# A change to a kernel

A Trainium2 kernel in Tile. Each change is traced through the code before it is run; then its result is given, and at the end why.

## The inputs

From the reference program:

~~~python
D_MODEL = 1024
BATCH = 1
SEQ = 1024
DEPTH = 1
PLE_DIM = 256
MIX_WIDTH = D_MODEL
ATTN_WIDTH = MIX_WIDTH // 2
SGU_WIDTH = MIX_WIDTH - ATTN_WIDTH
HEAD_DIM = 64
N_ATTN_HEADS = ATTN_WIDTH // HEAD_DIM
N_SGU_GROUPS = 4
SGU_GROUP_DIM = SGU_WIDTH // N_SGU_GROUPS
SGU_CHUNK = 128
DILATION_PAIRS = ((128, 1), (512, 4), (2048, 16))
QBLK = 128
D_FF = ((8 * D_MODEL + 3 * 256 - 1) // (3 * 256)) * 256
PROJ_COLS = 3 * ATTN_WIDTH + 2 * SGU_WIDTH
EPS = 1e-6
NEG = -1e30
kernel_name = "hybrid_dilated_attn_gmlp_block"
_drawn_inputs = setup_inputs
def setup_inputs(seed: int = 0) -> dict:
    key = jax.random.key(seed)
    ks = jax.random.split(key, 20)
    f32 = jnp.float32
    def nrm(k, shape, scale):
        return jax.random.normal(k, shape, f32) * scale
    def gain(k, shape):
        return 1.0 + 0.05 * jax.random.normal(k, shape, f32)
    L = DEPTH
    return {
        "x": jax.random.normal(ks[0], (BATCH, SEQ, D_MODEL), f32),
        "p": jax.random.normal(ks[1], (DEPTH, BATCH, SEQ, PLE_DIM), f32),
        "ln_pre_mix": gain(ks[2], (L, D_MODEL)),
        "w_in": nrm(ks[3], (L, D_MODEL, PROJ_COLS), D_MODEL ** -0.5),
        "sgu_ln_g": gain(ks[4], (L, SGU_GROUP_DIM)),
        "sgu_ln_b": nrm(ks[5], (L, SGU_GROUP_DIM), 0.02),
        "w_spatial": nrm(ks[6], (L, N_SGU_GROUPS, SGU_CHUNK, SGU_CHUNK), SGU_CHUNK ** -0.5),
        "b_spatial": gain(ks[7], (L, N_SGU_GROUPS, SGU_CHUNK)),
        "attn_out_norm": gain(ks[8], (L, ATTN_WIDTH)),
        "sgu_out_norm": gain(ks[9], (L, SGU_WIDTH)),
        "w_out": nrm(ks[10], (L, MIX_WIDTH, D_MODEL), MIX_WIDTH ** -0.5),
        "ln_post_mix": gain(ks[11], (L, D_MODEL)),
        "ln_pre_ffn": gain(ks[12], (L, D_MODEL)),
        "w_gate_up": nrm(ks[13], (L, D_MODEL, 2 * D_FF), D_MODEL ** -0.5),
        "w_down": nrm(ks[14], (L, D_FF, D_MODEL), D_FF ** -0.5),
        "ln_post_ffn": gain(ks[15], (L, D_MODEL)),
        "w_pe_gate": nrm(ks[16], (L, D_MODEL, D_MODEL), D_MODEL ** -0.5),
        "b_pe_gate": nrm(ks[17], (L, D_MODEL), 0.02),
        "w_pe_proj": nrm(ks[18], (L, PLE_DIM, D_MODEL), PLE_DIM ** -0.5),
    }
def setup_inputs(seed=0):
    import zlib
    import numpy as np
    out = dict(_drawn_inputs(seed))
    spreads = {}
    factors = {'sgu_ln_g': 15.116, 'sgu_ln_b': 30.38, 'b_pe_gate': 29.152, 'b_spatial': 4.555}
    for name, (base, spread) in spreads.items():
        noise = np.random.default_rng([zlib.crc32(name.encode()), seed]).standard_normal(out[name].shape)
        drawn = base * np.exp(spread * noise) if base else spread * noise
        out[name] = __import__('jax').numpy.asarray(drawn.astype(out[name].dtype))
    for name, factor in factors.items():
        out[name] = (out[name] * factor).astype(out[name].dtype)
    return out
~~~

## The kernel

This version passes the check below. Lines that stand in the diff are not repeated here, as marked.

~~~python
# ... lines 1 to 3 stand in the diff
import concourse.tile as tile
from concourse import mybir
from concourse._compat import with_exitstack
F32 = mybir.dt.float32
F32R = mybir.dt.float32r
AF = mybir.ActivationFunctionType
ALU = mybir.AluOpType
PSUM = bass.MemoryType.PSUM
P = 128
S = 1024
D = 1024
NT = S // P
KT = D // P
H = 8
HD = 64
AW = 512
FF = 2816
PLE = 256
# ... lines 22 to 36 stand in the diff
        uid[0] += 1
        return f"{s}_{uid[0]}"
    def B(dt=F32, shape=(P, 2048)):
        return blk.tile(list(shape), dt, tag="b", name=nm("b"))
    def M(dt=F32, shape=(P, 1024)):
# ... lines 42 to 54 stand in the diff
        nc.vector.tensor_tensor(out=lo, in0=x, in1=f32(hi), op=ALU.subtract)
    def rows(w, k0, nk, c0, ncol):
        return w[k0 * P : (k0 + nk) * P, c0 : c0 + ncol].rearrange("(k p) n -> p k n", p=P)
    w_in, w_out, w_gu, w_dn = (a[n][0] for n in ("w_in", "w_out", "w_gate_up", "w_down"))
    w_pg, w_pp = a["w_pe_gate"][0], a["w_pe_proj"][0]
    def piece_a(w, c0, kk):
        return (4, [(rows(w, 4 * kk, 4, c0, 512), slice(0, 512))])
    def piece_2(w, c0, c1):
# ... lines 63 to 74 stand in the diff
        if g > 0:
# ... lines 76 to 105 stand in the diff
        nc.sync.dma_start(tile_ap, src.partition_broadcast(P))
    def rstd_from(ssq, n, count):
        r = T1(n)
        nc.gpsimd.tensor_scalar(
            out=r, in0=ssq, scalar1=1.0 / count, scalar2=EPS, op0=ALU.mult, op1=ALU.add
        )
        r2 = T1(n)
        nc.gpsimd.tensor_tensor(out=r2, in0=r, in1=mhalf[:, :n], op=ALU.pow)
        return r2
    def sumsq(x, junk):
        acc = T1()
        nc.scalar.activation(junk, x, AF.Square, accum_out=acc)
        return acc
    def norm_apply(dst, x, rstd, g):
        nc.vector.scalar_tensor_tensor(
            out=dst, in0=x, scalar=rstd, in1=g, op0=ALU.mult, op1=ALU.mult
        )
    def transpose_split(src, dst):
        for kk in range(src.shape[1] // 512):
            ps = PB((P, 4, P))
# ... lines 126 to 131 stand in the diff
    def mm3(ps, l, r, first, last):
# ... lines 133 to 214 stand in the diff
                op0=ALU.subtract, op1=ALU.mult,
# ... lines 216 to 494 stand in the diff
    dist = row + (S - P) - col
    count = sum(
# ... lines 497 to 506 stand in the diff
        'w_down', 'ln_post_ffn', 'w_pe_gate', 'b_pe_gate', 'w_pe_proj']
def kernel(**inputs):
    import concourse.bacc as bacc
    from concourse.bass_utils import run_bass_kernel_spmd
    nc = bacc.Bacc("TRN2", target_bir_lowering=False, num_devices=1, dynamic_dma_scratch_size=1024)
    arrays, aps = {}, {}
    given = {n: np.ascontiguousarray(inputs[n]) for n in _INS}
    given.update(shape_constants())
    for name, v in given.items():
        arrays[f"in_{name}"] = v
        aps[name] = nc.dram_tensor(f"in_{name}", v.shape, mybir.dt.from_np(v.dtype), kind="ExternalInput").ap()
    out = nc.dram_tensor("out_0", (1, S, D), F32, kind="ExternalOutput").ap()
    with tile.TileContext(nc) as tc:
        hybrid_block(tc, aps, out)
    r = run_bass_kernel_spmd(nc, [arrays], core_ids=[0])
    return r.results[0]["out_0"]
~~~

## The check

Each version is built for the chip and then run in the instruction-level simulator with its race detector on. The run must end, and the outputs must be finite and agree with the reference within bounds. A version can fail by a data race, a semaphore race, a deadlock, NaN or inf, wrong values, a read of memory that it has not written, or a refusal by the build. The simulator fills memory that was never written with NaN and refuses most reads of bytes that still belong to an earlier tile. Tile gives a tile its slot at its first write; tiles of one tag take their slots in the order in which the code first writes them, while other ready work may be reordered; a deadlock over slots is found when the kernel is built. The race detector takes semaphore waits and drains, with what follows from them, as order. Queue order serves between TensorE's matmuls and transposes, except in the row-tile case below; on another engine it does not order a compute instruction's write after an earlier compute instruction's read, whatever the distance. It also counts as data races, when nothing orders them, two engines on one PSUM bank and 32-partition quadrant, reads included; two matmuls from different row tiles of one tiling mode into one bank and quadrant; and two Pool instructions in which different Q7 cores both read or both write the same 16 partitions, the cores being counted from each operand's start partition. A wait on an engine's compute instruction covers its earlier compute instructions. Most reads of SBUF or PSUM bytes last written under another tensor's name are refused, padding included.

## Change 1, to the kernel above

~~~diff
--- before.py
+++ after.py
@@ -1,3 +1,4 @@
+import heapq
 from contextlib import ExitStack
 import numpy as np
 import concourse.bass as bass
@@ -22,15 +23,35 @@
 EPS = 1e-6
 NEG = -1e30
 DILATIONS = ((128, 1), (512, 4), (2048, 16))
+class Weave:
+    def __init__(self):
+        self.now, self.seq, self.heap = 0.0, 0, []
+    def add(self, us):
+        self.now += us
+    def go(self, gen, after=0.0):
+        self.seq += 1
+        heapq.heappush(self.heap, (self.now + after, self.seq, gen))
+    def pump(self):
+        while self.heap and self.heap[0][0] <= self.now:
+            _, _, gen = heapq.heappop(self.heap)
+            wait = next(gen, None)
+            if wait is not None:
+                self.go(gen, wait)
+    def tick(self, us):
+        self.now += us
+        self.pump()
+    def need(self, ready):
+        while not ready():
+            self.now = max(self.now, self.heap[0][0])
+            self.pump()
 @with_exitstack
 def hybrid_block(ctx: ExitStack, tc, a, out):
     nc = tc.nc
-    blk = ctx.enter_context(tc.tile_pool(name="blk", bufs=21))
-    mid = ctx.enter_context(tc.tile_pool(name="mid", bufs=6))
-    sml = ctx.enter_context(tc.tile_pool(name="sml", bufs=4))
-    gpool = ctx.enter_context(tc.tile_pool(name="gpool", bufs=3))
+    blk = ctx.enter_context(tc.tile_pool(name="blk", bufs=18))
+    mid = ctx.enter_context(tc.tile_pool(name="mid", bufs=13))
+    sml = ctx.enter_context(tc.tile_pool(name="sml", bufs=9))
     cst = ctx.enter_context(tc.tile_pool(name="cst", bufs=1))
-    tiny = ctx.enter_context(tc.tile_pool(name="tiny", bufs=8))
+    tiny = ctx.enter_context(tc.tile_pool(name="tiny", bufs=24))
     psp = ctx.enter_context(tc.tile_pool(name="psp", bufs=8, space=PSUM))
     uid = [0]
     def nm(s):
@@ -42,13 +63,11 @@
         return mid.tile(list(shape), dt, tag="m", name=nm("m"))
     def SM(dt=F32, shape=(P, 512)):
         return sml.tile(list(shape), dt, tag="s", name=nm("s"))
-    def G(src):
-        g = gpool.tile([P, 1024], F32, tag="g", name=nm("g"))
-        return g
     def PB(shape=(P, 512)):
         return psp.tile(list(shape), F32, tag="p", name=nm("p"))
     def T1(n=1):
         return tiny.tile([P, 8], F32, tag="t", name=nm("t"))[:, :n]
+    W = Weave()
     def f32(ap):
         return ap.bitcast(F32)
     def split_lo(lo, x, hi):
@@ -63,12 +82,12 @@
         return (8, [(rows(w, 0, 8, c0, P), slice(0, P)), (rows(w, 0, 8, c1, P), slice(P, 2 * P))])
     def piece_r(w, k0):
         return (2, [(rows(w, k0, 2, 0, 1024), slice(0, 1024))])
+    NG = FF // P // 2
     pieces = []
-    for c0 in (2048, 1536, 1024):
+    for c0 in (1024, 2048, 1536):
         pieces += [piece_a(w_in, c0, kk) for kk in range(2)]
     pieces += [piece_2(w_in, p * P, AW + p * P) for p in range(4)]
-    pieces += [piece_a(w_out, nh * 512, kk) for nh in range(2) for kk in range(2)]
-    NG = FF // P // 2
+    pieces += [piece_a(w_out, nh * 512, kk) for kk in (1, 0) for nh in range(2)]
     for g in range(NG + 1):
         if g < NG:
             pieces += [piece_2(w_gu, n * P, FF + n * P) for n in (2 * g, 2 * g + 1)]
@@ -76,30 +95,41 @@
             pieces.append(piece_r(w_dn, 2 * (g - 1)))
     pieces.append(piece_r(w_pp, 0))
     pieces += [piece_a(w_pg, nh * 512, kk) for nh in range(2) for kk in range(2)]
-    ready = []
-    nextp = [0]
-    def load_piece():
-        k, parts = pieces[nextp[0]]
-        nextp[0] += 1
-        w = 2048 // k
-        raw, hi, lo = B(), B(F32R), B(F32R)
-        rv = raw.rearrange("p (k n) -> p k n", k=k)
-        for src, cols in parts:
-            nc.sync.dma_start(rv[:, :, cols], src)
-        for c in range(2):
-            cs = slice(1024 * c, 1024 * (c + 1))
-            nc.scalar.copy(hi[:, cs], raw[:, cs])
-            split_lo(lo[:, cs], raw[:, cs], hi[:, cs])
-        ready.append(tuple(t.rearrange("p (k n) -> p k n", k=k) for t in (hi, lo)))
-    def ahead(n):
-        while nextp[0] < len(pieces) and len(ready) < n:
-            load_piece()
-    def take(n=1, look=2):
-        ahead(n + look)
-        got = [ready.pop(0) for _ in range(n)]
-        return got if n > 1 else got[0]
+    class Stream:
+        def __init__(self):
+            self.loaded, self.taken, self.ready = 0, 0, {}
+        def load(self, delay=8.0):
+            i = self.loaded
+            self.loaded += 1
+            k, parts = pieces[i]
+            raw = B()
+            rv = raw.rearrange("p (k n) -> p k n", k=k)
+            for src, cols in parts:
+                nc.sync.dma_start(rv[:, :, cols], src)
+            W.go(self.split(i, raw, k), delay)
+        def split(self, i, raw, k):
+            hi, lo = B(F32R), B(F32R)
+            for c in range(4):
+                cs = slice(512 * c, 512 * (c + 1))
+                nc.scalar.copy(hi[:, cs], raw[:, cs])
+                split_lo(lo[:, cs], raw[:, cs], hi[:, cs])
+                if c < 3:
+                    yield 1.0
+            self.ready[i] = tuple(t.rearrange("p (k n) -> p k n", k=k) for t in (hi, lo))
+        def ahead(self, n, delay=8.0):
+            while self.loaded < min(len(pieces), self.taken + n):
+                self.load(delay)
+        def take(self, n=1, look=1):
+            self.ahead(n + look)
+            got = []
+            for _ in range(n):
+                W.need(lambda: self.taken in self.ready)
+                got.append(self.ready.pop(self.taken))
+                self.taken += 1
+            return got if n > 1 else got[0]
+    stream = Stream()
     ident = cst.tile([P, P], F32, name="ident")
-    stat = cst.tile([P, 64], F32, name="stat")
+    fold = cst.tile([P, HD], F32, name="fold")
     mhalf = cst.tile([P, 8], F32, name="mhalf")
     nc.vector.memset(mhalf, -0.5)
     def bcast(tile_ap, src):
@@ -126,6 +156,7 @@
             for j in range(4):
                 c = (4 * kk + j) * P
                 nc.tensor.transpose(ps[:, j, :], src[:, c : c + P], ident)
+            W.add(0.43)
             hi, lo = dst(kk)
             nc.scalar.copy(hi, ps)
             split_lo(lo, ps, hi)
@@ -133,82 +164,114 @@
         nc.tensor.matmul(ps, l[0], r[0], start=first, stop=False)
         nc.tensor.matmul(ps, l[0], r[1], start=False, stop=False)
         nc.tensor.matmul(ps, l[1], r[0], start=False, stop=last)
+    def gemm(ps, terms):
+        for i, (l, r) in enumerate(terms):
+            mm3(ps, l, r, i == 0, i == len(terms) - 1)
+            W.add(0.648)
+            if i % 4 == 3 and i < len(terms) - 1:
+                W.pump()
     class Feat:
         def __init__(self):
-            self.t = {}
+            self.t, self.done = {}, set()
         def tiles(self, half, kk):
             if (half, kk) not in self.t:
                 self.t[half, kk] = tuple(B(F32R, (P, 4, 512)) for _ in range(2))
             return self.t[half, kk]
-        def dst(self, t):
+        def fill(self, t, src):
             c = (t % 4) * P
-            return lambda kk: tuple(x[:, :, c : c + P] for x in self.tiles(t // 4, kk))
+            transpose_split(src, lambda kk: tuple(x[:, :, c : c + P] for x in self.tiles(t // 4, kk)))
+            self.done.add(t)
+        def need(self, *ts):
+            W.need(lambda: all(t in self.done for t in ts))
         def tok(self, t, k):
             c = (t % 4) * P
             return tuple(x[:, k % 4, c : c + P] for x in self.tiles(t // 4, k // 4))
         def wide(self, half, k):
             return tuple(x[:, k % 4, :] for x in self.tiles(half, k // 4))
+    def tok_terms(feat, t, wp):
+        return [
+            (feat.tok(t, k), (wp[k // 4][0][:, k % 4, :], wp[k // 4][1][:, k % 4, :]))
+            for k in range(KT)
+        ]
+    def feat_terms(feat, half, wp, c):
+        return [((wp[0][:, k, c], wp[1][:, k, c]), feat.wide(half, k)) for k in range(KT)]
     x = a["x"][0]
-    g_pre = G(None)
-    nc.sync.dma_start(ident, a["c_ident"])
-    bcast(g_pre, a["ln_pre_mix"][0])
     aT = Feat()
-    def x_tile(t):
-        xt = M()
-        nc.sync.dma_start(xt, x[t * P : (t + 1) * P, :])
+    g_pre = M()
+    xts = {}
+    def x_load(t):
+        xts[t] = M()
+        nc.sync.dma_start(xts[t], x[t * P : (t + 1) * P, :])
+    def x_chain(t):
+        xt = xts.pop(t)
         xn = M()
         rstd = rstd_from(sumsq(xt, xn), 1, D)
         norm_apply(xn, xt, rstd, g_pre)
-        transpose_split(xn, aT.dst(t))
+        yield 3.0
+        aT.fill(t, xn)
+    x_load(0)
+    nc.sync.dma_start(ident, a["c_ident"])
+    bcast(g_pre, a["ln_pre_mix"][0])
+    stream.load(3.0)
+    x_load(1)
+    stream.load(6.0)
+    for t in range(2, 5):
+        x_load(t)
+    for t in range(NT):
+        if t < 5:
+            W.go(x_chain(t), 0.0 if t < 2 else 4.0 * (t - 1))
     lng = cst.tile([P, P], F32, name="lng")
     lnb = cst.tile([P, P], F32, name="lnb")
     bsp = cst.tile([P, 4], F32, name="bsp")
     wsp = cst.tile([P, 4, P], F32, name="wsp")
     wmT = cst.tile([P, 4, P], F32, name="wmT")
+    brow = cst.tile([4, P], F32, name="brow")
+    nc.sync.dma_start(fold, a["c_fold"])
+    bcast(lng, a["sgu_ln_g"][0])
+    bcast(lnb, a["sgu_ln_b"][0])
+    nc.sync.dma_start(brow, a["b_spatial"][0])
+    nc.sync.dma_start(wsp, a["w_spatial"][0].rearrange("g i j -> i g j"))
     def spatial_weights():
-        bcast(lng, a["sgu_ln_g"][0])
-        bcast(lnb, a["sgu_ln_b"][0])
-        nc.sync.dma_start(bsp, a["b_spatial"][0].rearrange("g i -> i g"))
-        nc.sync.dma_start(wsp, a["w_spatial"][0].rearrange("g i j -> i g j"))
         for g in range(4):
             nc.gpsimd.affine_select(
                 out=wsp[:, g, :], in_=wsp[:, g, :], compare_op=ALU.is_ge, fill=0.0,
                 base=0, pattern=[[-1, P]], channel_multiplier=1,
             )
+        yield 4.0
         ps = PB((P, 4, P))
         for g in range(4):
             nc.tensor.transpose(ps[:, g, :], wsp[:, g, :], ident)
         nc.vector.tensor_copy(wmT, ps)
-    def gemm_tok(ps, feat, t, wp, n0=0, n1=512):
-        for k in range(KT):
-            hi, lo = wp[k // 4]
-            mm3(ps, feat.tok(t, k), (hi[:, k % 4, n0:n1], lo[:, k % 4, n0:n1]), k == 0, k == KT - 1)
-    zn = [None, None]
-    us = [None, None]
-    x_tile(0)
-    ahead(1)
-    x_tile(1)
-    ahead(2)
-    wz = take(2, 0)
-    spatial_weights()
+        pb = PB()[:, :4]
+        nc.tensor.transpose(pb, brow, ident[:4, :4])
+        nc.vector.tensor_copy(bsp, pb)
+        W.add(0.5)
+    W.go(spatial_weights(), 20.0)
+    vd = tc.dram_tile([S, AW], F32, name="vd")
+    sgud = tc.dram_tile([S, AW], F32, name="sgud")
+    wv = stream.take(2, 1)
     for t in range(NT):
-        if t + 2 < NT:
-            x_tile(t + 2)
-        if t == 4:
-            ahead(1)
-        if t % 4 == 0:
-            zn[t // 4] = B(F32, (P, 4, 4, P))
-        z = zn[t // 4][:, t % 4]
+        aT.need(t)
+        if t + 5 < NT:
+            x_load(t + 5)
+            W.go(x_chain(t + 5), 8.0)
         ps = PB()
-        gemm_tok(ps, aT, t, wz)
-        nc.scalar.activation(z.rearrange("p g c -> p (g c)"), ps, AF.Gelu_apprx_tanh)
-        st = SM(F32, (P, 4, 8))
-        for g in range(4):
-            nc.vector.bn_stats(st[:, g, :6], z[:, g, :])
+        gemm(ps, tok_terms(aT, t, wv))
+        v = SM()
+        nc.scalar.copy(v, ps)
+        nc.sync.dma_start(vd[t * P : (t + 1) * P, :], v)
+        if t >= 3:
+            stream.ahead(2 + (t - 3) // 2)
+        W.pump()
+    def z_chain(t, z):
+        st = T1(8), T1(8), T1(8), T1(8)
         mv = T1(8).rearrange("p (g c) -> p g c", c=2)
         for g in range(4):
-            nc.vector.bn_aggr(mv[:, g, :], st[:, g, :6])
+            nc.vector.bn_stats(st[g][:, :6], z[:, g, :])
+        for g in range(4):
+            nc.vector.bn_aggr(mv[:, g, :], st[g][:, :6])
         rs = rstd_from(mv[:, :, 1], 4, 1.0)
+        yield 2.0
         for g in range(4):
             nc.vector.tensor_scalar(
                 out=z[:, g, :], in0=z[:, g, :], scalar1=mv[:, g, 0:1], scalar2=rs[:, g : g + 1],
@@ -216,279 +279,374 @@
             )
         nc.vector.tensor_tensor(out=z, in0=z, in1=lng.unsqueeze(1).to_broadcast([P, 4, P]), op=ALU.mult)
         nc.vector.tensor_tensor(out=z, in0=z, in1=lnb.unsqueeze(1).to_broadcast([P, 4, P]), op=ALU.add)
-    wu = take(2, 1)
+    def mix_chain(t, z, u):
+        ps = PB((P, 4, P))
+        for g in range(4):
+            nc.tensor.matmul(ps[:, g, :], wmT[:, g, :], z[:, g, :], start=True, stop=True)
+        W.add(0.9)
+        for g in range(4):
+            ug = u[:, g * P : (g + 1) * P]
+            nc.vector.scalar_tensor_tensor(
+                out=ug, in0=ps[:, g, :], scalar=bsp[:, g : g + 1], in1=ug, op0=ALU.add, op1=ALU.mult
+            )
+        nc.sync.dma_start(sgud[t * P : (t + 1) * P, :], u)
+        return
+        yield
+    wz = stream.take(2, 2)
+    wu = stream.take(2, 1)
     for t in range(NT):
-        if t % 4 == 0:
-            us[t // 4] = B(F32, (P, 4, 512))
+        z = SM(F32, (P, 4, P))
         ps = PB()
-        gemm_tok(ps, aT, t, wu)
-        nc.scalar.activation(us[t // 4][:, t % 4, :], ps, AF.Gelu_apprx_tanh)
-    wv = take(2, 1)
-    vs = [None, None]
-    for t in range(NT):
-        if t % 4 == 0:
-            vs[t // 4] = B(F32, (P, 4, 512))
+        gemm(ps, tok_terms(aT, t, wz))
+        nc.scalar.activation(z.rearrange("p g c -> p (g c)"), ps, AF.Gelu_apprx_tanh)
+        W.go(z_chain(t, z), 0.5)
         ps = PB()
-        gemm_tok(ps, aT, t, wv)
-        nc.scalar.copy(vs[t // 4][:, t % 4, :], ps)
-    for half in range(2):
-        for g in range(4):
-            ps = PB((P, 4, P))
-            nc.tensor.matmul(ps, wmT[:, g, :], zn[half][:, :, g, :], start=True, stop=True)
-            ug = us[half][:, :, g * P : (g + 1) * P]
-            nc.vector.scalar_tensor_tensor(
-                out=ug, in0=ps, scalar=bsp[:, g : g + 1], in1=ug, op0=ALU.add, op1=ALU.mult
+        u = SM()
+        gemm(ps, tok_terms(aT, t, wu))
+        nc.scalar.activation(u, ps, AF.Gelu_apprx_tanh)
+        W.go(mix_chain(t, z, u), 3.0)
+        W.pump()
+    qk = {}
+    def project_qk(pr):
+        wp = stream.take(1, 1 if pr < 3 else 2)
+        hi, lo = B(F32R, (P, 2, 1024)), B(F32R, (P, 2, 1024))
+        for half in range(2):
+            cs = slice(half * 512, (half + 1) * 512)
+            for n in range(2):
+                ps = PB()
+                gemm(ps, feat_terms(aT, half, wp, slice(n * P, (n + 1) * P)))
+                sc = HD**-0.5 if n == 0 else 1.0
+                nc.scalar.mul(hi[:, n, cs], ps, sc)
+                nc.vector.scalar_tensor_tensor(
+                    out=lo[:, n, cs], in0=ps, scalar=sc, in1=f32(hi[:, n, cs]),
+                    op0=ALU.mult, op1=ALU.subtract,
+                )
+                W.pump()
+        qk[pr] = (hi, lo)
+    att = [B(F32, (P, 4, AW)) for _ in range(2)]
+    den = cst.tile([P, H, NT], F32, name="den")
+    rden = cst.tile([P, H, NT], F32, name="rden")
+    nc.vector.memset(den, 0.0)
+    units_left = {t: 4 for t in range(4)}
+    after_block = {}
+    pairs_out = {}
+    def unit(pr, hh, Pq, vhl, bias):
+        h = 2 * pr + hh
+        qh, ql = qk[pr]
+        r = slice(hh * HD, (hh + 1) * HD)
+        es = []
+        for i in (2 * Pq, 2 * Pq + 1):
+            n = P * (i + 1)
+            e = M()
+            qs = slice(i * P, (i + 1) * P)
+            prev = None
+            for c0 in range(0, n, 512):
+                c1 = min(n, c0 + 512)
+                ps = PB()[:, : c1 - c0]
+                nc.tensor.matmul(ps, qh[r, 0, qs], qh[r, 1, c0:c1], start=True, stop=False)
+                nc.tensor.matmul(ps, qh[r, 0, qs], ql[r, 1, c0:c1], start=False, stop=False)
+                nc.tensor.matmul(ps, ql[r, 0, qs], qh[r, 1, c0:c1], start=False, stop=True)
+                W.add(3 * max(0.1, 0.216 * (c1 - c0) / 512))
+                m = T1()
+                o = (7 - i) * P
+                nc.vector.tensor_tensor_reduce(
+                    out=e[:, c0:c1], in0=ps, in1=bias[:, o + c0 : o + c1], scale=-1.0,
+                    scalar=3.0e38 if prev is None else prev, op0=ALU.add, op1=ALU.min, accum_out=m,
+                )
+                prev = m
+            nc.scalar.activation(
+                e[:, :n], e[:, :n], AF.Exp, bias=prev, scale=-1.0, accum_out=den[:, h, i : i + 1]
             )
-    qk = []
-    for pr in range(4):
-        hi, lo = take(1, 2 if pr < 2 else 1)
-        t = B(F32, (P, 2, 1024))
-        qk.append(t)
-        for n in range(2):
-            for half in range(2):
-                ps = PB()
-                for k in range(KT):
-                    c = slice(n * P, (n + 1) * P)
-                    mm3(ps, (hi[:, k, c], lo[:, k, c]), aT.wide(half, k), k == 0, k == KT - 1)
-                nc.scalar.mul(t[:, n, half * 512 : (half + 1) * 512], ps, HD**-0.5 if n == 0 else 1.0)
-    dist, logc = G(None), G(None)
-    nc.sync.dma_start(dist, a["c_dist"])
-    nc.sync.dma_start(logc, a["c_logc"])
-    den = cst.tile([P, NT, H, 2], F32, name="den")
-    nc.vector.memset(den, 0.0)
-    att = [B(F32, (P, 4, 512)) for _ in range(2)]
-    for pr in range(4):
-        qh, ql = B(F32R, (P, 2, 1024)), B(F32R, (P, 2, 1024))
-        for n in range(2):
-            nc.scalar.copy(qh[:, n], qk[pr][:, n])
-            split_lo(ql[:, n], qk[pr][:, n], qh[:, n])
-        vhl, bias = [], []
-        for hh in range(2):
-            h = 2 * pr + hh
-            v = M(F32R, (P, 8, P))
-            for half in range(2):
-                src = vs[half][:, :, h * HD : (h + 1) * HD]
-                hi = v[:, 4 * half : 4 * half + 4, 0:HD]
-                nc.scalar.copy(hi, src)
-                split_lo(v[:, 4 * half : 4 * half + 4, HD:], src, hi)
-            vhl.append(v)
-            b = M()
-            nc.vector.scalar_tensor_tensor(
-                out=b, in0=dist, scalar=-(2.0 ** -(h + 1)), in1=logc, op0=ALU.mult, op1=ALU.add
+            es.append(e)
+            yield 0.3
+        yield 3.0
+        nj = 2 * Pq + 2
+        po = PB()[:, :256]
+        todo = []
+        def av():
+            b, eh, el = todo.pop(0)
+            for jj in range(2):
+                j = 2 * b + jj
+                lone = j == nj - 1
+                for s, ee in ((0, eh), (1, el)):
+                    nc.tensor.matmul(
+                        po[:, P:] if lone else po, vhl[:, j, :],
+                        ee[:, jj, :P] if lone else ee[:, jj, :],
+                        start=(j == 0 and s == 0), stop=(lone and s == 1),
+                    )
+                    W.add(0.107)
+        for b in range(nj // 2):
+            ps = PB((P, 2, 256))
+            for jj in range(2):
+                j = 2 * b + jj
+                lone = j == nj - 1
+                for ii in range(1 if lone else 0, 2):
+                    c = (ii if not lone else 0) * P
+                    nc.tensor.transpose(ps[:, jj, c : c + P], es[ii][:, j * P : (j + 1) * P], ident)
+            W.add(0.4)
+            w = 512 if b < nj // 2 - 1 else 384
+            fl = lambda z: z.rearrange("p a b -> p (a b)")[:, :w]
+            eh, el = SM(F32R, (P, 2, 256)), SM(F32R, (P, 2, 256))
+            nc.scalar.copy(fl(eh), fl(ps))
+            split_lo(fl(el), fl(ps), fl(eh))
+            todo.append((b, eh, el))
+            yield 0.8
+            if len(todo) > 1:
+                av()
+        yield 1.0
+        av()
+        oT = M()[:, :256]
+        nc.scalar.copy(oT, po)
+        yield 1.0
+        if (pr, Pq) not in pairs_out:
+            pairs_out[pr, Pq] = PB((P, 2, 2, HD))
+        pt = pairs_out[pr, Pq]
+        for ii in range(2):
+            nc.tensor.matmul(pt[:, ii, hh, :], oT[:, ii * P : (ii + 1) * P], fold, start=True, stop=True)
+        W.add(0.3)
+        t0 = 2 * Pq
+        nc.vector.reciprocal(rden[:, h, t0 : t0 + 2], den[:, h, t0 : t0 + 2])
+        dst = att[t0 // 4][:, t0 % 4 : t0 % 4 + 2, h * HD : (h + 1) * HD]
+        nc.vector.tensor_tensor(
+            out=dst, in0=pt[:, :, hh, :],
+            in1=rden[:, h, t0 : t0 + 2].unsqueeze(2).to_broadcast([P, 2, HD]), op=ALU.mult,
+        )
+        done_units.add((pr, hh, Pq))
+        if h == H - 1:
+            after_block[Pq]()
+    done_units = set()
+    def attention(ratio):
+        for pr in range(4):
+            while pr not in qk:
+                yield 1.0
+            v = M(F32, (P, 8, P))
+            nc.sync.dma_start(
+                v, vd[:, pr * P : (pr + 1) * P].rearrange("(j p) c -> p j c", p=P)
             )
-            bias.append(b)
-        for Pq in range(4):
-            oT = SM(F32, (P, 2, 256))
+            biases, vhls = [], []
             for hh in range(2):
-                h = 2 * pr + hh
-                r = slice(hh * HD, (hh + 1) * HD)
-                es = []
-                for i in (2 * Pq, 2 * Pq + 1):
-                    n = P * (i + 1)
-                    e = M()
-                    qs = slice(i * P, (i + 1) * P)
-                    prev = None
-                    for c0 in range(0, n, 512):
-                        c1 = min(n, c0 + 512)
-                        ps = PB()[:, : c1 - c0]
-                        nc.tensor.matmul(ps, qh[r, 0, qs], qh[r, 1, c0:c1], start=True, stop=False)
-                        nc.tensor.matmul(ps, qh[r, 0, qs], ql[r, 1, c0:c1], start=False, stop=False)
-                        nc.tensor.matmul(ps, ql[r, 0, qs], qh[r, 1, c0:c1], start=False, stop=True)
-                        m = T1()
-                        o = (7 - i) * P
-                        nc.vector.tensor_tensor_reduce(
-                            out=e[:, c0:c1], in0=ps, in1=bias[hh][:, o + c0 : o + c1], scale=-1.0,
-                            scalar=3.0e38 if prev is None else prev, op0=ALU.add, op1=ALU.min, accum_out=m,
-                        )
-                        prev = m
-                    nc.scalar.activation(
-                        e[:, :n], e[:, :n], AF.Exp, bias=prev, scale=-1.0, accum_out=den[:, i, h, 0:1]
-                    )
-                    es.append(e)
-                nj = 2 * Pq + 2
-                eh, el = B(F32R, (P, 8, 256)), B(F32R, (P, 8, 256))
-                for b in range(nj // 2):
-                    ps = PB((P, 2, 256))
-                    for jj in range(2):
-                        j = 2 * b + jj
-                        lone = j == nj - 1
-                        for ii in range(1 if lone else 0, 2):
-                            c = (ii if not lone else 0) * P
-                            nc.tensor.transpose(ps[:, jj, c : c + P], es[ii][:, j * P : (j + 1) * P], ident)
-                    w = 512 if b < nj // 2 - 1 else 384
-                    fl = lambda z: z.rearrange("p a b -> p (a b)")[:, :w]
-                    dh, dl = eh[:, 2 * b : 2 * b + 2, :], el[:, 2 * b : 2 * b + 2, :]
-                    nc.scalar.copy(fl(dh), fl(ps))
-                    split_lo(fl(dl), fl(ps), fl(dh))
-                po = PB()[:, :256]
-                for j in range(nj):
-                    lone = j == nj - 1
-                    for s, ee in ((0, eh), (1, el)):
-                        nc.tensor.matmul(
-                            po[:, P:] if lone else po, vhl[hh][:, j, :],
-                            ee[:, j, :P] if lone else ee[:, j, :],
-                            start=(j == 0 and s == 0), stop=(lone and s == 1),
-                        )
-                nc.scalar.copy(oT[:, hh, :], po)
-            pt = PB((P, 2, 2, P))
+                b = M()
+                nc.sync.dma_start(b, a["c_bias"][2 * pr + hh])
+                biases.append(b)
+            yield 5.0
             for hh in range(2):
-                for ii in range(2):
-                    nc.tensor.transpose(pt[:, hh, ii, :], oT[:, hh, ii * P : (ii + 1) * P], ident)
-            tmp = SM(F32, (P, 512))[:, :256].rearrange("p (h i c) -> p h i c", h=2, i=2)
-            nc.scalar.copy(tmp, pt[:, :, :, HD:])
-            t0 = 2 * Pq
-            dst = att[t0 // 4][:, t0 % 4 : t0 % 4 + 2, 2 * pr * HD : (2 * pr + 2) * HD]
-            dst = dst.rearrange("p i (h c) -> p h i c", h=2)
-            nc.vector.tensor_tensor(out=dst, in0=pt[:, :, :, :HD], in1=tmp, op=ALU.add)
-    g_out, g_post, g_ffn = G(None), G(None), G(None)
+                vhl = M(F32R, (P, 8, P))
+                src = v[:, :, hh * HD : (hh + 1) * HD]
+                nc.scalar.copy(vhl[:, :, 0:HD], src)
+                split_lo(vhl[:, :, HD:], src, vhl[:, :, 0:HD])
+                vhls.append(vhl)
+            for Pq in range(4):
+                for hh in range(2):
+                    W.go(unit(pr, hh, Pq, vhls[hh], biases[hh]))
+                    yield ratio * (0.9 + 1.35 * Pq)
+    project_qk(0)
+    W.go(attention(1.8))
+    for pr in range(1, 4):
+        project_qk(pr)
+    g_out, g_post, g_ffn = M(), M(), M()
     bcast(g_out[:, :AW], a["attn_out_norm"][0])
     bcast(g_out[:, AW:], a["sgu_out_norm"][0])
+    h1d = tc.dram_tile([S, D], F32, name="h1d")
+    fT = Feat()
+    gs, ga = {}, {}
+    def group_chain(t, v, c, dst):
+        xn = SM()
+        rstd = rstd_from(sumsq(v, xn), 1, AW)
+        norm_apply(xn, v, rstd, g_out[:, c])
+        yield 3.0
+        hl = M(F32R, (P, 2, 4, P))
+        transpose_split(xn, lambda kk: (hl[:, 0], hl[:, 1]))
+        dst[t] = hl
+    def sgu_chain(t):
+        u = SM()
+        nc.sync.dma_start(u, sgud[t * P : (t + 1) * P, :])
+        yield 4.0
+        yield from group_chain(t, u, slice(AW, D), gs)
+    def half_terms(hl, wp):
+        return [((hl[:, 0, k], hl[:, 1, k]), (wp[0][:, k, :], wp[1][:, k, :])) for k in range(4)]
+    def attn_done(Pq):
+        def run():
+            for t in (2 * Pq, 2 * Pq + 1):
+                W.go(group_chain(t, att[t // 4][:, t % 4, :], slice(0, AW), ga), 0.5 + (t % 2))
+        return run
+    for Pq in range(4):
+        after_block[Pq] = attn_done(Pq)
+    W.go(sgu_chain(0))
+    W.go(sgu_chain(1))
+    part = [B(F32, (P, 2, D)) for _ in range(4)]
+    ws = stream.take(2, 1)
+    for t in range(NT):
+        W.need(lambda: t in gs)
+        if t + 2 < NT:
+            W.go(sgu_chain(t + 2))
+        hl = gs.pop(t)
+        for nh in range(2):
+            ps = PB()
+            gemm(ps, half_terms(hl, ws[nh]))
+            nc.scalar.copy(part[t // 2][:, t % 2, nh * 512 : (nh + 1) * 512], ps)
+            W.pump()
     bcast(g_post, a["ln_post_mix"][0])
     bcast(g_ffn, a["ln_pre_ffn"][0])
-    rden = cst.tile([P, NT, H], F32, name="rden")
-    h1d = tc.dram_tile([S, D], F32, name="h1d")
-    fT = Feat()
-    wo = take(4, 0)
-    gt = {}
-    def groups(t):
-        nc.vector.reciprocal(rden[:, t], den[:, t, :, 0])
-        av = att[t // 4][:, t % 4, :].rearrange("p (h c) -> p h c", h=H)
-        nc.vector.tensor_tensor(
-            out=av, in0=av, in1=rden[:, t].unsqueeze(2).to_broadcast([P, H, HD]), op=ALU.mult
-        )
-        src = M()
-        for i, v in enumerate((att[t // 4][:, t % 4, :], us[t // 4][:, t % 4, :])):
-            c = slice(i * AW, (i + 1) * AW)
-            rstd = rstd_from(sumsq(v, src[:, c]), 1, AW)
-            norm_apply(src[:, c], v, rstd, g_out[:, c])
-        gh, gl = M(F32R, (P, 8, P)), M(F32R, (P, 8, P))
-        transpose_split(src, lambda kk: (gh[:, 4 * kk : 4 * kk + 4], gl[:, 4 * kk : 4 * kk + 4]))
-        gt[t] = (gh, gl)
-    def project(t):
-        gh, gl = gt.pop(t)
+    def h_chain(t, xt):
+        m = part[t // 2][:, t % 2, :]
+        f = M()
+        rstd = rstd_from(sumsq(m, f), 1, D)
+        norm_apply(m, m, rstd, g_post)
+        nc.vector.tensor_tensor(out=m, in0=m, in1=xt, op=ALU.add)
+        nc.sync.dma_start(h1d[t * P : (t + 1) * P, :], m)
+        yield 3.0
+        rstd = rstd_from(sumsq(m, f), 1, D)
+        norm_apply(f, m, rstd, g_ffn)
+        yield 3.5
+        fT.fill(t, f)
+    wa = stream.take(2, 1)
+    for t in range(NT):
+        W.need(lambda: t in ga)
+        hl = ga.pop(t)
         xt = M()
         nc.sync.dma_start(xt, x[t * P : (t + 1) * P, :])
-        pss = []
-        h1 = M()
-        acc = T1(2)
         for nh in range(2):
             ps = PB()
-            for k in range(KT):
-                hi, lo = wo[2 * nh + k // 4]
-                mm3(ps, (gh[:, k], gl[:, k]), (hi[:, k % 4], lo[:, k % 4]), k == 0, k == KT - 1)
-            nc.scalar.activation(
-                h1[:, nh * 512 : (nh + 1) * 512], ps, AF.Square, accum_out=acc[:, nh : nh + 1]
-            )
-            pss.append(ps)
-        ssq = T1()
-        nc.gpsimd.tensor_tensor(out=ssq, in0=acc[:, 0:1], in1=acc[:, 1:2], op=ALU.add)
-        rstd = rstd_from(ssq, 1, D)
-        for nh in range(2):
-            c = slice(nh * 512, (nh + 1) * 512)
-            norm_apply(h1[:, c], pss[nh], rstd, g_post[:, c])
-        nc.vector.tensor_tensor(out=h1, in0=h1, in1=xt, op=ALU.add)
-        nc.sync.dma_start(h1d[t * P : (t + 1) * P, :], h1)
-        f = xt
-        rstd = rstd_from(sumsq(h1, f), 1, D)
-        norm_apply(f, h1, rstd, g_ffn)
-        transpose_split(f, fT.dst(t))
-    groups(0)
-    for t in range(NT):
-        if t + 1 < NT:
-            groups(t + 1)
-        project(t)
-    acc_t = [B(F32, (P, 2, 1024)) for _ in range(4)]
+            gemm(ps, half_terms(hl, wa[nh]))
+            dst = part[t // 2][:, t % 2, nh * 512 : (nh + 1) * 512]
+            nc.vector.tensor_tensor(out=dst, in0=ps, in1=dst, op=ALU.add)
+            W.pump()
+        W.go(h_chain(t, xt), 0.5)
+    acc_t = [None] * 4
     ys = {}
-    def gate_up(g):
-        yh, yl = B(F32R, (P, 2, 1024)), B(F32R, (P, 2, 1024))
-        ys[g] = (yh, yl)
-        for n in range(2):
-            hi, lo = take(1, 2)
-            for half in range(2):
-                pg, pu = PB(), PB()
-                for m, ps in ((0, pg), (1, pu)):
-                    c = slice(m * P, (m + 1) * P)
-                    for k in range(KT):
-                        mm3(ps, (hi[:, k, c], lo[:, k, c]), fT.wide(half, k), k == 0, k == KT - 1)
-                cs = slice(half * 512, (half + 1) * 512)
+    def gate_up_unit(g, n, half, wp):
+        yh, yl = ys[g]
+        pg, pu = PB(), PB()
+        for m, ps in ((0, pg), (1, pu)):
+            gemm(ps, feat_terms(fT, half, wp, slice(m * P, (m + 1) * P)))
+            if m == 0:
                 sg = SM()
                 nc.scalar.activation(sg, pg, AF.Silu)
-                y = SM()
-                nc.vector.tensor_tensor(out=y, in0=pu, in1=sg, op=ALU.mult)
-                nc.scalar.copy(yh[:, n, cs], y)
-                split_lo(yl[:, n, cs], y, yh[:, n, cs])
-    def down(g, after=None):
+            W.pump()
+        cs = slice(half * 512, (half + 1) * 512)
+        y = SM()
+        nc.vector.tensor_tensor(out=y, in0=pu, in1=sg, op=ALU.mult)
+        nc.scalar.copy(yh[:, n, cs], y)
+        split_lo(yl[:, n, cs], y, yh[:, n, cs])
+    def gate_up(g):
+        ys[g] = B(F32R, (P, 2, 1024)), B(F32R, (P, 2, 1024))
+        if g == 0:
+            wp = stream.take(2, 1)
+            for half in range(2):
+                fT.need(*range(4 * half, 4 * half + 4))
+                for n in range(2):
+                    gate_up_unit(g, n, half, wp[n])
+        else:
+            for n in range(2):
+                wp = stream.take(1, 2)
+                for half in range(2):
+                    gate_up_unit(g, n, half, wp)
+    def down(g):
         yh, yl = ys.pop(g)
-        hi, lo = take(1, 2 if g < NG - 1 else 0)
+        hi, lo = stream.take(1, 2)
         for t in range(NT):
             ts = slice(t * P, (t + 1) * P)
+            if g == 0 and t % 2 == 0:
+                acc_t[t // 2] = B(F32, (P, 2, 1024))
             for nh in range(2):
                 cs = slice(nh * 512, (nh + 1) * 512)
                 ps = PB()
-                for k in range(2):
-                    mm3(ps, (yh[:, k, ts], yl[:, k, ts]), (hi[:, k, cs], lo[:, k, cs]), k == 0, k == 1)
+                gemm(ps, [((yh[:, k, ts], yl[:, k, ts]), (hi[:, k, cs], lo[:, k, cs])) for k in range(2)])
                 dst = acc_t[t // 2][:, t % 2, cs]
                 if g == 0:
                     nc.vector.tensor_copy(dst, ps)
                 else:
                     nc.vector.tensor_tensor(out=dst, in0=ps, in1=dst, op=ALU.add)
+                W.pump()
+            if g == NG - 1:
+                W.go(ffn_out(t), 0.5)
+    p = a["p"][0][0]
+    h2s = {}
+    gains = []
+    def ffn_out(t):
+        y = acc_t[t // 2][:, t % 2, :]
+        g_pf = gains[0]
+        h1 = M()
+        nc.sync.dma_start(h1, h1d[t * P : (t + 1) * P, :])
+        junk = M()
+        rstd = rstd_from(sumsq(y, junk), 1, D)
+        norm_apply(y, y, rstd, g_pf)
+        nc.vector.tensor_tensor(out=y, in0=y, in1=h1, op=ALU.add)
+        while t > 1 and t - 2 not in h2s:
+            yield 1.0
+        yield 5.0
+        hT = B(F32R, (P, 2, 8, P))
+        transpose_split(y, lambda kk: (hT[:, 0, 4 * kk : 4 * kk + 4], hT[:, 1, 4 * kk : 4 * kk + 4]))
+        h2s[t] = (y, hT)
+    def embed_prep():
+        for src in ("ln_post_ffn", "b_pe_gate"):
+            g = M()
+            bcast(g, a[src][0])
+            gains.append(g)
+    pT = []
+    def p_chain():
+        pT.extend(B(F32R, (P, 2, 1024)) for _ in range(2))
+        for t in range(0, NT, 2):
+            pt = SM()
+            nc.sync.dma_start(
+                pt.rearrange("p (t c) -> p t c", t=2),
+                p[t * P : (t + 2) * P, :].rearrange("(t p) c -> p t c", p=P),
+            )
+            yield 5.0
+            ps = PB((P, 4, P))
+            for tt in range(2):
+                for k in range(2):
+                    c = tt * PLE + k * P
+                    nc.tensor.transpose(ps[:, 2 * k + tt, :], pt[:, c : c + P], ident)
+            W.add(0.43)
+            hi, lo = (x[:, :, t * P : (t + 2) * P].rearrange("p k (t c) -> p k t c", t=2) for x in pT)
+            pv = ps.rearrange("p (k t) c -> p k t c", k=2)
+            nc.scalar.copy(hi, pv)
+            split_lo(lo, pv, hi)
     for g in range(NG + 1):
         if g < NG:
             gate_up(g)
+        if g == NG - 1:
+            embed_prep()
+        if g == NG:
+            W.go(p_chain())
         if g > 0:
             down(g - 1)
-    g_pf, b_pe = G(None), G(None)
-    bcast(g_pf, a["ln_post_ffn"][0])
-    bcast(b_pe, a["b_pe_gate"][0])
-    p = a["p"][0][0]
-    pT = tuple(B(F32R, (P, 2, 1024)) for _ in range(2))
-    for t in range(0, NT, 2):
-        ps = PB((P, 4, P))
-        for tt in range(2):
-            pt = SM()[:, :PLE]
-            nc.sync.dma_start(pt, p[(t + tt) * P : (t + tt + 1) * P, :])
-            for k in range(2):
-                nc.tensor.transpose(ps[:, 2 * k + tt, :], pt[:, k * P : (k + 1) * P], ident)
-        hi, lo = (x[:, :, t * P : (t + 2) * P].rearrange("p k (t c) -> p k t c", t=2) for x in pT)
-        pv = ps.rearrange("p (k t) c -> p k t c", k=2)
-        nc.scalar.copy(hi, pv)
-        split_lo(lo, pv, hi)
-    wpp = take(1, 0)
-    wpg = take(4, 0)
-    h2s = {}
-    def finish_ffn(t):
-        y = acc_t[t // 2][:, t % 2, :]
-        h1 = M()
-        nc.sync.dma_start(h1, h1d[t * P : (t + 1) * P, :])
-        h2 = M()
-        rstd = rstd_from(sumsq(y, h2), 1, D)
-        norm_apply(h2, y, rstd, g_pf)
-        nc.vector.tensor_tensor(out=h2, in0=h2, in1=h1, op=ALU.add)
-        hT = B(F32R, (P, 2, 8, P))
-        transpose_split(h2, lambda kk: (hT[:, 0, 4 * kk : 4 * kk + 4], hT[:, 1, 4 * kk : 4 * kk + 4]))
-        h2s[t] = (h2, hT)
-    def embed(t):
-        h2, hT = h2s.pop(t)
+    wpp = stream.take(1, 1)
+    pps = {}
+    for t in range(NT):
         ts = slice(t * P, (t + 1) * P)
+        if t % 2 == 0:
+            pps[t // 2] = B(F32, (P, 2, D))
         for nh in range(2):
             cs = slice(nh * 512, (nh + 1) * 512)
-            pg, pp = PB(), PB()
-            for k in range(KT):
-                hi, lo = wpg[2 * nh + k // 4]
-                mm3(pg, (hT[:, 0, k], hT[:, 1, k]), (hi[:, k % 4], lo[:, k % 4]), k == 0, k == KT - 1)
-            for k in range(2):
-                mm3(pp, (pT[0][:, k, ts], pT[1][:, k, ts]), (wpp[0][:, k, cs], wpp[1][:, k, cs]), k == 0, k == 1)
+            ps = PB()
+            gemm(ps, [((pT[0][:, k, ts], pT[1][:, k, ts]), (wpp[0][:, k, cs], wpp[1][:, k, cs])) for k in range(2)])
+            nc.scalar.copy(pps[t // 2][:, t % 2, cs], ps)
+            W.pump()
+        stream.ahead(min(4, 1 + t // 2))
+    wpg = stream.take(4, 0)
+    b_pe = gains[1]
+    for t in range(NT):
+        W.need(lambda: t in h2s)
+        h2, hT = h2s[t]
+        ts = slice(t * P, (t + 1) * P)
+        pp = pps[t // 2][:, t % 2, :]
+        for nh in range(2):
+            cs = slice(nh * 512, (nh + 1) * 512)
+            ps = PB()
+            gemm(ps, [
+                ((hT[:, 0, k], hT[:, 1, k]),
+                 (wpg[2 * nh + k // 4][0][:, k % 4, :], wpg[2 * nh + k // 4][1][:, k % 4, :]))
+                for k in range(KT)
+            ])
             gate = SM()
-            nc.vector.tensor_tensor(out=gate, in0=pg, in1=b_pe[:, cs], op=ALU.add)
+            nc.vector.tensor_tensor(out=gate, in0=ps, in1=b_pe[:, cs], op=ALU.add)
             nc.scalar.activation(gate, gate, AF.Sigmoid)
-            nc.vector.tensor_tensor(out=gate, in0=pp, in1=gate, op=ALU.mult)
-            nc.vector.tensor_tensor(out=h2[:, cs], in0=h2[:, cs], in1=gate, op=ALU.add)
-        nc.sync.dma_start(out[0][ts, :], h2)
-    finish_ffn(0)
-    for t in range(NT):
-        if t + 1 < NT:
-            finish_ffn(t + 1)
-        embed(t)
+            nc.vector.tensor_tensor(out=gate, in0=pp[:, cs], in1=gate, op=ALU.mult)
+            nc.vector.tensor_tensor(out=gate, in0=gate, in1=h2[:, cs], op=ALU.add)
+            nc.sync.dma_start(out[0][ts, cs], gate)
+            W.pump()
 def shape_constants():
     row = np.arange(P)[:, None]
     col = np.arange(S)[None, :]
@@ -497,10 +655,11 @@
         ((dist >= 0) & (dist % d == 0) & (dist <= w)).astype(np.int64) for w, d in DILATIONS
     )
     logc = np.where(count > 0, np.log(np.maximum(count, 1)), NEG)
+    slopes = 2.0 ** -(np.arange(H) + 1.0)
     return {
         "c_ident": np.eye(P, dtype=np.float32),
-        "c_dist": dist.astype(np.float32),
-        "c_logc": logc.astype(np.float32),
+        "c_fold": np.tile(np.eye(HD), (2, 1)).astype(np.float32),
+        "c_bias": (logc - slopes[:, None, None] * dist).astype(np.float32),
     }
 _INS = ['x', 'p', 'ln_pre_mix', 'w_in', 'sgu_ln_g', 'sgu_ln_b', 'w_spatial', 'b_spatial',
         'attn_out_norm', 'sgu_out_norm', 'w_out', 'ln_post_mix', 'ln_pre_ffn', 'w_gate_up',
~~~

### Trace

1. Hunks in order.
- Weave: a build-time clock with a heap of generators. It emits no instruction and only fixes the code order.
- Pools: `blk` 21→18, `mid` 6→13, `sml` 4→9, `tiny` 8→24, `gpool` removed; PSUM stays at 8 bufs.
- Pieces: w_in order 1024, 2048, 1536; w_out ordered by kk (1, 0).
- Stream: `load` writes raw (tag "b"); `split` writes hi and lo later, in four parts.
- `fold`, `brow`, `rden` in cst; `gemm`, `Feat.fill/need`.
- v goes to DRAM `vd`, the SGU output to `sgud`; z/u chains per tile in tag "s".
- Attention becomes units run from the heap, with bias from `c_bias` and the fold matmul.
- w_out in two halves through `part`; `h_chain`; FFN; `ffn_out`, `p_chain`, `pps`, final embed loop.
- Constants `c_fold` and `c_bias`.

2. Space, in bytes per partition. blk 18×8192 = 147456; mid 13×4096 = 53248; sml 9×2048 = 18432; tiny 24×32 = 768. cst: ident 512, fold 256, mhalf 32, lng 512, lnb 512, bsp 32 (padded), wsp 2048, wmT 2048, brow 512, den 256, rden 256, together 6976. The sum is 226880. The Trainium skill gives 224 KiB active per partition, 229376 bytes, less the descriptor scratch, which this kernel sets by `dynamic_dma_scratch_size=1024`. That leaves about 228,200, so about 1,300 bytes remain.

3. Is the attention output right? `po[:, P:] if lone` receives only the odd query block for j = nj-1, and `ps[:, jj, 0:P]` holds the transpose of `es[1]`; w = 384 covers exactly 256+128 columns. vhl columns 0:64 are hi and 64:128 lo, and `fold` (two stacked 64×64 identities) adds them. Both hh write `pairs_out[pr, Pq]` in one bank with start=True. The Trainium skill says that the first matmul clears bits and not data, over its bank and quadrants; each output is a single start/stop matmul on its own columns, so nothing is lost.

4. Can `after_block[Pq]()` fire before some other head of that Pq has written `att`? It fires for h = 7, whose unit is launched last of its Pq. All units of one Pq have equal yields, and ties go by `seq`, so earlier units stay ahead. `after_block` is filled after `project_qk(3)` with no pump between `qk[pr] = (hi, lo)` and the fill. Closed.

5. Are the first writers of new buffers in place? `den` is memset before its accumulators. `brow` is DMA-loaded before `nc.tensor.transpose(pb, brow, ident[:4, :4])`. `gains[0]` is set by `embed_prep()` at g = 10, before `ffn_out`, which first starts in down(10). All have a writer first.

6. Slots of "b" in the V phase. aT takes 8 and wv 4. Pieces 2 and 3 add 4 tiles, and piece 4 adds raw, hi, lo: 19 over 18 slots. The lo of piece 4 waits for wv, whose release needs the gemms of t = 6, 7; those need aT, whose "b" tiles are written earlier. Reordering of ready work resolves this wait.

7. Slots of "b" at the end: which tiles are held until the embed loop? `h2, hT = h2s[t]` is followed by gemms on hT, by `in1=h2[:, cs]`, and by `pp[:, cs]`.
- h2 is `y = acc_t[t // 2][:, t % 2, :]`, so the 4 acc tiles live until embed.
- `pps[t // 2] = B(F32, (P, 2, D))`: 4 tiles, read only in embed.
- `hT = B(F32R, (P, 2, 8, P))`: one 8192-byte tile per t, last read in embed.
- wpg: 4 pieces, 8 tiles hi/lo, all taken before the loop by `stream.take(4, 0)`.

8. How many hT are written in code order before the last wpg piece? The clock is run from the start of down(10), at 0. Each gemm of 2 terms adds 1.296, each t about 2.6, with a pump after each gemm.
- `W.go(ffn_out(0), 0.5)` at 2.6: due 3.1, pumped at 3.9; since t ≤ 1 there is only `yield 5.0`, due 8.9; hT0 is written at about 9.
- hT1 follows at about 12.
- ffn_out(2) starts at about 9 and waits for `t - 2 not in h2s`. h2s[0] exists at about 9, then 5 more: about 15.
- Each later pair follows about 5 to 6 after. ffn_out(7) is launched just as down(10) ends (about 21, or 26 with the transposes' additions) and writes hT7 by about 32.

9. Is that throttle tied to embed? `h2s` is only indexed in the embed loop and never popped, and `h2s[t] = (y, hT)` is set as soon as the transposes are emitted. The throttle therefore delays hT(t) behind hT(t-2) only; it never waits for a release.

10. The weight loads. Down(10) takes w_dn's last piece with look 2, so w_pp and wpg0 are loaded. `wpp = stream.take(1, 1)` adds none. In the pps loop `stream.ahead(min(4, 1 + t // 2))` loads wpg1 at t = 2, wpg2 at t = 4 and wpg3 at t = 6. The loop starts at about 26 and lasts another 21 or more, so t = 6 falls at about 42, and the split comes 8 later. All eight hT and all four pps tiles are written in code before wpg3's hi and lo. Any remaining generator due earlier would also be run by `W.need` inside the take.

11. Simultaneous need. Releasing hT(t) requires both nh gemms; nh = 1 uses `wpg[2 * nh + k // 4]`, that is wpg2 and wpg3. The pps and acc tiles are released after the gate of nh = 1 too. So before wpg3's lo gets a slot, no hT, pps or acc tile can be freed: 4 + 4 + 8 = 16. wpg0 to wpg3 need 8 more, none freed before the embed gemms of t = 7. The total is 24 against `bufs=18`, with raw tiles on top.

12. Can reordering save it? Tiles of one tag are first written in code order, so wpg2 and wpg3 cannot take slots ahead of the hT written before them. With pT and wpp freed after the pps loop, 18 slots hold the 16 tiles plus wpg0's two; wpg1's hi, if not taken earlier, already has no slot. Had wpg1 been earlier, a later hT or pps tile would be the stuck one. Either way embed of t = 0 needs wpg2 and wpg3, which wait for slots held by tiles that embed must release. This is a cycle.

13. Remaining places. The M tag near the end holds 2 gains plus h1 and junk per ffn_out, freed within each chain. PSUM tiles there are consumed at once. Neither adds a fault.

14. Weighing: values, operands and space show no fault, though the space margin is thin. The slot cycle of steps 7 to 12 holds on every schedule, because it follows from code order and counts: at most two hT could fit beside 16 other tiles, and eight are written first. The forecast is that the build finds a deadlock over the "b" slots.

Verdict before the run: it deadlocks (chance of passing: 9 in 100).

### Result

The version deadlocked.

~~~text
DeadlockException: Deadlock detected!
Tile b_1135_5414 (needed by I-5422, InstTensorCopy from kernel.py::557) is waiting for a slot of tag 'b' of pool 'blk' (bufs=18); all of that tag's slots are held by b_1004_4521, b_1005_4522, b_1007_4530, b_1008_4531, b_1047_4736, b_1048_4737, b_1050_4745, b_1051_4746, b_1067_4817, b_1068_4818, b_1102_5114, b_1103_5115, b_1111_5177, b_1112_5178, b_1122_5308, b_1123_5309, b_1129_5378, b_1130_5381.
Tile p_1148_5491 (needed by I-5492, InstMatmult from kernel.py::164) is waiting for a slot of tag 'p' of pool 'psp' (bufs=8); all of that tag's slots are held by p_1136_5415, p_1137_5423, p_1138_5431, p_1141_5443, p_1143_5454, p_1144_5464, p_1145_5474, p_1146_5482.
If the tiles on a line above must be live at the same time, raise bufs= for their tag or give some of them another tag.
  line 678, in kernel: with tile.TileContext(nc) as tc:
~~~

## Trying a fix

The "b" line stops earlier than steps 7 to 12: `b_1135_5414`, needed by I-5422, is `acc_t[1]` in `down(0)`, at the `tensor_copy` after six matmuls. Slots: `fT` 8, `ys[0]` and `ys[1]` 4, `w_dn` hi/lo 2, next gate piece hi/lo 2, following raw `b_1129_5378`, and `acc_t[0]`, `b_1130_5381`: 18. Raw needs hi/lo behind `acc_t[1]` to free itself; everything else needs later code. The "p" line holds eight results whose copies wait. `blk` 21→18 set it off. A repair can give the accumulators other room; `mid` has 13 slots, nearly idle there. The tail needs a second cure: even without them, eight hT, four `pps` and nine weight tiles make 21, so hT must wait for embed, as the h2s throttle does not.

~~~diff
--- before.py
+++ after.py
@@ -513,5 +513,5 @@
             W.pump()
         W.go(h_chain(t, xt), 0.5)
-    acc_t = [None] * 4
+    acc_t = [None] * NT
     ys = {}
     def gate_up_unit(g, n, half, wp):
@@ -547,11 +547,11 @@
         for t in range(NT):
             ts = slice(t * P, (t + 1) * P)
-            if g == 0 and t % 2 == 0:
-                acc_t[t // 2] = B(F32, (P, 2, 1024))
+            if g == 0:
+                acc_t[t] = M()
             for nh in range(2):
                 cs = slice(nh * 512, (nh + 1) * 512)
                 ps = PB()
                 gemm(ps, [((yh[:, k, ts], yl[:, k, ts]), (hi[:, k, cs], lo[:, k, cs])) for k in range(2)])
-                dst = acc_t[t // 2][:, t % 2, cs]
+                dst = acc_t[t][:, cs]
                 if g == 0:
                     nc.vector.tensor_copy(dst, ps)
@@ -563,7 +563,8 @@
     p = a["p"][0][0]
     h2s = {}
+    spent = set()
     gains = []
     def ffn_out(t):
-        y = acc_t[t // 2][:, t % 2, :]
+        y = acc_t[t]
         g_pf = gains[0]
         h1 = M()
@@ -573,5 +574,5 @@
         norm_apply(y, y, rstd, g_pf)
         nc.vector.tensor_tensor(out=y, in0=y, in1=h1, op=ALU.add)
-        while t > 1 and t - 2 not in h2s:
+        while t > 1 and t - 2 not in spent:
             yield 1.0
         yield 5.0
@@ -648,4 +649,5 @@
             nc.sync.dma_start(out[0][ts, cs], gate)
             W.pump()
+        spent.add(t)
 def shape_constants():
     row = np.arange(P)[:, None]
~~~

Pool sizes stay. In "m", eight accumulators, two gains, `h1` and `junk` make 12 of 13. In "b", the FFN has 12 fixed tiles and 6 slots for weights; an excess hi or lo waits only for TensorE work that needs no further "b" slot. The tail peaks at two hT, four `pps` and nine weight tiles, 15 of 18. Embed of t always lets t+2 proceed. The risk is a fault in the parts that the deadlock kept from running. Chance of passing: 77 in 100.

The patched version passed the check.

The run confirms that the patched version builds and passes; it was not run on a chip. The patch cures the fault. It gives up the early hT transposes: from t = 2 each waits for embed of t - 2. Correction: "15 of 18" leaves out `pT` and `wpp`, four tiles live until the `pps` loop's TensorE work ends. That "`blk` 21→18 set it off" was not tested alone, nor was the need for the `spent` hunk.

## Why change 1 failed

The rule that decides the case comes from the check: same-tag tiles are first written in code order, so when every slot is held and each holder can be freed only by work that needs the waiting tile or one written after it in code, no slot is ever freed. Before the change `load_piece` wrote raw, hi and lo together, so no raw awaited a later split, and `blk` had three more slots. By count, the embed loop's cycle falls under the same rule.

On a chip. The build stops while the instructions are being ordered, so no program exists and nothing reaches a chip.

The trace in hindsight. Right outcome, wrong place: steps 7 to 12 put the cycle in the embed loop, but the build stops in `down(0)`, where no step counted "b". Step 6's "19 over 18" omits piece 5, which `stream.ahead(2 + (t - 3) // 2)` loads at t = 7, but its conclusion held: the patched version leaves that phase as it was and passed. The cycle of steps 7 to 12 was never run alone. The patched version lacks it by count: the accumulators are in "m" and `t - 2 not in spent` lets only two hT exist before embed starts.

To carry over. When a change cuts a pool's `bufs`, adds prefetch or makes tiles live longer, total the live tiles of each tag it touches in every phase. Where they fill the slots, ask which holders can be freed without the next tile in code order or any after it.
